# A change to a kernel

A Trainium2 kernel in raw Bass. Each change is traced through the code before it is run; then its result is given, and at the end why.

## The inputs

From the reference program:

~~~python
D_MODEL = 1024
BATCH = 1
SEQ = 256
DEPTH = 2
CHUNK = 64
Q_BLOCK = 128
MLA_HEADS = 8
MLA_NOPE = 64
MLA_ROPE = 32
MLA_V = 64
Q_LORA = 384
KV_LORA = 256
ROPE_THETA = 10000.0
SB_HEADS = 8
SB_DIM = 64
C_HEADS = 16
C_DIM = 64
LEFT_CHUNKS = 8
BAND = (LEFT_CHUNKS + 1) * CHUNK
REL_CLIP = 256
D_FF = -(-8 * D_MODEL // (3 * 256)) * 256
EVEN_IN = Q_LORA + KV_LORA + MLA_ROPE + 3 * SB_HEADS * SB_DIM
MIX_EVEN = MLA_HEADS * MLA_V + SB_HEADS * SB_DIM
MIX_ODD = C_HEADS * C_DIM
N_EVEN = (DEPTH + 1) // 2
N_ODD = DEPTH // 2
RMS_EPS = 1e-6
DEPTH_2 = 1
HEAD_DIM = 64
W_BR = D_MODEL // 2
N_BRANCH = 3
H_A = W_BR // HEAD_DIM
MOBA_BLOCK = 256
MOBA_TOPK = 3
MOBA_QCHUNK = 32
DIL_PAIRS = ((128, 1), (512, 4), (2048, 16))
N_DIL = len(DIL_PAIRS)
H_B = W_BR // HEAD_DIM
DIL_QCHUNK = 64
H_C = W_BR // HEAD_DIM
KV_C = 2
SWA_WINDOW = 128
N_BUCKETS = 32
REL_MAX_DIST = 2048
H_TOT = H_A + N_DIL * H_B + H_C
OFF_A = 0
OFF_B = H_A
OFF_C = H_A + N_DIL * H_B
EPS = 1e-6
def setup_inputs(seed=0):
    out = dict(first_inputs(seed))
    for name, value in second_inputs(seed + 1).items():
        if name != "x":
            out[name + "_2"] = value
    return out
def setup_inputs(seed=0):
    import zlib
    import numpy as np
    out = dict(_drawn_inputs(seed))
    spreads = {}
    factors = {'ev_g_cq': 8.0,
     'ev_g_ckv': 6.355,
     'od_rel_bias': 4.66,
     'ln_g_2': 8.0,
     'qk_g_2': 8.0,
     'sinks_2': 189.834,
     'rel_bias_2': 2.863}
    for name, (base, spread) in spreads.items():
        noise = np.random.default_rng([zlib.crc32(name.encode()), seed]).standard_normal(out[name].shape)
        drawn = base * np.exp(spread * noise) if base else spread * noise
        out[name] = __import__('jax').numpy.asarray(drawn.astype(out[name].dtype))
    for name, factor in factors.items():
        out[name] = (out[name] * factor).astype(out[name].dtype)
    return out
~~~

## The kernel

This version passes the check below. Parts that the changes do not touch are left out, as marked.

~~~python
import math
from contextlib import ExitStack
import numpy as np
import concourse.bass as bass
from concourse import mybir
P = 128
TB = 2
S = TB * P
D = 1024
KT = D // P
FF = 2816
FT = 256
# ... lines 13 to 15 left out
HD = 64
# ... lines 17 to 32 left out
        self.unit = 0
# ... lines 34 to 37 left out
        self.bank = 0
# ... lines 39 to 41 left out
        self.unit = self.unit + 1
        self.slot = (self.slot + 1) % RING
def build_program(nc, x, w_in0, g_cq, w_uq, g_ckv, w_ukv, w_out0, w_qkv, rel_band, w_out1, g_mix, g_ffn,
# ... lines 45 to 50 left out
    with ctx:
        def sb(name, shape, dt=f32):
# ... lines 53 to 58 left out
        oT_hi = sb("oT_hi", [P, KT, S], f32r)
        oT_lo = sb("oT_lo", [P, KT, S], f32r)
# ... lines 61 to 66 left out
        logit = sb("logit", [P, 3, 2, 384])
# ... lines 68 to 80 left out
        negmax8 = sb("negmax8", [P, TB, 8])
        total8 = sb("total8", [P, TB, 8])
        negmax = sb("negmax", [P, TB, 40])
        total = sb("total", [P, TB, 40])
        rtotal = sb("rtotal", [P, 2, TB, 2])
        comb = sb("comb", [P, 8, TB, 8])
        cs = comb[:, :, :, :].rearrange("p a b c -> p (a b c)").rearrange("p (b i c) -> p b i c", b=TB, i=2)
        tabT = sb("tabT", [32, 40])
# ... lines 89 to 91 left out
        flat_logit = logit[:, :, :, :].rearrange("p a b c -> p (a b c)")
# ... lines 93 to 98 left out
        keeps = [flat_bias[:, 768 * i:768 * i + 768].rearrange("p (j c) -> p j c", j=2) for i in range(2)]
# ... lines 100 to 114 left out
        onehot = flat_heads[0:32, 1792:1792 + REL]
        rel_f = flat_heads[0:40, 0:REL]
        dist_m = flat_heads[0:40, 384:384 + REL]
# ... lines 118 to 124 stand in the diff
        stream_banks = {norm: acc_banks + pair_banks if norm in (FFN0, FFN1) else turn_banks + pair_banks
# ... lines 126 to 132 stand in the diff
        gains_set = sem("gains_set")
        gains_merged = sem("gains_merged")
        consts = sem("consts")
# ... lines 136 to 138 left out
        lo_done = sem("lo_done")
        unit_used = sem("unit_used")
        blk0_done = sem("blk0_done")
        acc_read = sem("acc_read")
# ... lines 143 to 154 left out
        qkT_done = sem("qkT_done")
        qkT_read = sem("qkT_read")
        logit_done = sem("logit_done")
        logit_read = sem("logit_read")
# ... lines 159 to 161 left out
        prT_done = sem("prT_done")
        prT_act = sem("prT_act")
        prT_dve = sem("prT_dve")
        normed = sem("normed")
        out_done = sem("out_done")
        out_hi = sem("out_hi")
        out_read = sem("out_read")
# ... lines 169 to 182 left out
        def since(e, s, v):
            if isinstance(v, int) and v <= 0:
                return
            e.wait_ge(s, v)
        def key_cols(blk):
            return (slice(0, 128), slice(128, 256)) if blk == 0 else (slice(128, 384), slice(0, 256))
# ... lines 189 to 192 left out
        def _(sp):
# ... lines 194 to 278 left out
        def _(pool):
# ... lines 280 to 293 left out
            band = bias[:, 2:4, :, :].rearrange("p a b c -> p (a b) c")
# ... lines 295 to 305 left out
        def _(pe):
# ... lines 307 to 325 left out
            def chunk_unit(x_hi, x_lo, kts, width, first, last, between=None):
                pe.wait_ge(lo_done, n.unit + 1)
# ... lines 328 to 336 left out
                done.then_inc(unit_used, 1)
# ... lines 338 to 344 left out
            def proj_half(kts, blk, first, last, ahead=0):
                slot = (n.slot + ahead) % RING
                if blk == 0:
                    pe.wait_ge(lo_done, n.unit + (ahead + 1))
# ... lines 349 to 357 left out
                if blk == 1:
                    done.then_inc(unit_used, 1)
# ... lines 360 to 371 left out
            def turn_stream(norm):
# ... lines 373 to 382 left out
                n.fresh = n.bank
                n.bank = n.bank + 4
                n.h += TB
            def turn_pair(kind, t, banks=(0,)):
                qkT_ps = qk_banks[banks[t % len(banks)]]
                since(pe, qkT_read, n.turn - min(t, len(banks) - 1))
                turn_tokens(t, qkT_ps)
            def turn_tokens(t, bank):
                for i in range(4):
                    src = qkv[:, i // 2, i % 2, P * (t % 4):P * (t % 4) + P]
                    done = transpose(bank[:, P * i:P * i + P], src, ident[:, :])
                done.then_inc(qkT_done, 1)
                n.turn = n.turn + 1
            def turn_heads(tile, t, bank):
                for i in range(4):
                    done = transpose(bank[0:MLA_QK, P * i:P * i + P], tile[:, i % 2, 2 * t + i // 2, :], ident[:, :])
                done.then_inc(qkT_done, 1)
                n.turn = n.turn + 1
            def logits(kind, t, pair0, turn0):
                pe.wait_ge(qkT_read, turn0 + (t + 1))
                since(pe, logit_read, pair0 + t)
                for j in range(2):
                    if kind == "mla":
                        q, k = [tile[0:MLA_QK, t, S * j:S * j + S] for tile in (qkT, kT_mla)]
                    else:
                        q, k = [qkT[HD * j:HD * j + HD, t % 4, S * i:S * i + S] for i in range(2)]
                    mm(pair_ps[:, j, 0:128], q[:, 0:128], k[:, 0:128], start=True, stop=True)
                    done = mm(pair_ps[:, j, 128:384], q[:, 128:256], k, start=True, stop=True)
                done.then_inc(logit_done, 1)
            def turn_probs(kind, t, pair0):
                if kind == "mla" or kind == "band":
                    pe.wait_ge(normed, pair0 + (t + 1) - 4)
                else:
                    pe.wait_ge(prob_done, pair0 + (t + 1))
                since(pe, prT_act, pair0 + t)
# ... lines 418 to 442 stand in the diff
                done.then_inc(out_done, 1)
            def attention_step(kind, s, pair0, turn0, lag=1):
                if s < 4:
                    logits(kind, s, pair0, turn0)
                if lag <= s < 4 + lag:
                    turn_probs(kind, s - lag, pair0)
                if lag < s:
                    values(kind, s - lag - 1, pair0)
            def group_ready(qk, copied):
                pe.wait_ge(qk_ready, qk)
                pe.wait_ge(acc_read, copied)
# ... lines 454 to 456 left out
            def project_and_attend(widths, kind, qk, copied):
                pair0, turn0 = n.pair, n.turn
                s = 0
                for width in widths:
                    for k0 in (0, 4):
                        def between(blk, s=s):
                            if s == 0 and blk == 1:
                                group_ready(qk, copied)
                                turn_pair(kind, 0)
                            if s == 1:
                                turn_pair(kind, 1 + blk)
                            if s == 5 and blk == 1:
                                attention_step(kind, 5, pair0, turn0)
                        chunk_unit(uT_hi, uT_lo, range(k0, k0 + 4), width, k0 == 0, k0 == 4, between)
                        if s == 1:
                            turn_pair(kind, 3)
                        if s < 5:
                            attention_step(kind, s, pair0, turn0)
                        s += 1
                n.pair = pair0 + 4
            def halves(x_hi, x_lo, kts, width, first, last, between):
# ... lines 478 to 484 left out
            def output_piece(kt0, i, blk, halves=(0, 1), first=False, last=False):
                slot = (n.slot + i) % RING
                if blk == 0:
                    pe.wait_ge(lo_done, n.unit + (i + 1))
                wh, wl = [w[:, slot, :].rearrange("p (k c) -> p k c", k=2) for w in (w_hi, w_lo)]
                for k, kt in enumerate((kt0, kt0 + 1)):
                    xh, xl = oT_hi[:, kt, tokens(blk)], oT_lo[:, kt, tokens(blk)]
                    for j, (xp, wp) in enumerate(((xh, wh), (xh, wl), (xl, wh))):
                        for half in halves:
                            done = mm(acc[2 * blk + half][:, :], xp, wp[:, k, 512 * half:512 * half + 512],
                                      start=first and k == 0 and j == 0, stop=last and k == 1 and j == 2)
                return done
            def band_mixer():
                pair0, turn0, copied = n.pair, n.turn, 2 * n.chunk
                def turned(t, after):
                    def run():
                        pe.wait_ge(acc_read, copied + after)
                        since(pe, qkT_read, turn0 + t)
                        turn_tokens(t, qkT_ps[:, :])
                    return run
                def logs(t):
                    return lambda: logits("band", t, pair0, turn0)
                def probs(t):
                    return lambda: turn_probs("band", t, pair0)
                def vals(t):
                    def run():
                        pe.wait_ge(acc_read, copied + (6 if t < 4 else 12))
                        values("band", t, pair0)
                    return run
# ... lines 514 to 517 left out
                chunk_of(512, (logs(3), probs(1)), (vals(0),), (probs(2), vals(1)), (probs(3), vals(2)))
                chunk_of(512, none, (turned(4, 8), vals(3)), (turned(5, 8),), (logs(4),))
                chunk_of(512, (logs(5),), (turned(6, 10),), (turned(7, 10), probs(4)), (logs(6),))
                logs(7)()
                probs(5)()
# ... lines 523 to 547 stand in the diff
                    n.next_unit()
            def first_mixer():
                def distances():
                    pe.wait_ge(consts, CONSTS)
                    pe.wait_ge(gains_set, 2)
                    mm(acc[2][0:40, 0:REL], tabT[:, :], onehot[:, :], start=True, stop=True).then_inc(tab_done, 1)
                def stick_turns(t0, copied):
                    def run():
                        pe.wait_ge(acc_read, copied)
                        if t0 == 0:
                            pe.wait_ge(rel_ready, 1)
                        else:
                            pe.wait_ge(turned_lo, n.bank)
                        for j in range(2):
                            turn_tokens(t0 + j, side_banks[j])
                    return run
                def sb_logits(t):
                    return lambda: logits("sb", t, 0, 0)
                def sb_probs(t):
                    return lambda: turn_probs("sb", t, 0)
                def sb_values(t):
                    def run():
                        pe.wait_ge(acc_read, 10)
                        values("sb", t, 0)
                    return run
                def turn_cq():
                    pe.wait_ge(acc_read, 4)
                    pe.wait_ge(qkT_read, 2)
                    turn(lambda k, blk: cq[:, blk, P * k:P * k + P], 3, side_banks)
                def turn_ckv():
                    pe.wait_ge(acc_read, 8)
                    pe.wait_ge(qkT_read, 3)
                    turn(lambda k, blk: ckv[:, blk, P * k:P * k + P], 2, side_banks)
                def turn_queries(t):
                    def run():
                        if t < 2:
                            pe.wait_ge(qk_ready, 1)
                            pe.wait_ge(logit_read, 4)
                        turn_mla(q_mla, t, t)
                    return run
                def turn_keys(t):
# ... lines 589 to 599 stand in the diff
                chunk_of(512, none, none, (distances,), none)
                chunk_of(384, none, (stick_turns(0, 2),), (sb_logits(0),), none)
                chunk_of(512, (sb_logits(1),), none, (turn_cq,), (sb_probs(0),))
                chunk_of(288, (sb_probs(1),), (stick_turns(2, 6),), none, (sb_logits(2),))
                chunk_of(512, none, (sb_logits(3),), (turn_ckv,), none)
                pe.wait_ge(turned_lo, n.bank - 1)
                halves(oT_hi, oT_lo, range(3), 384, True, True, (none, (sb_values(0),)))
                halves(oT_hi, oT_lo, range(3), 384, True, True, ((sb_probs(2),), (sb_values(1),)))
                pe.wait_ge(turned_lo, n.bank)
                halves(uT_hi, uT_lo, range(2), 512, True, True, (none, (sb_probs(3), sb_values(2))))
                halves(uT_hi, uT_lo, range(2), 512, True, True,
                       (none, (turn_queries(0), turn_queries(1), sb_values(3))))
# ... lines 612 to 647 stand in the diff
                    n.next_unit()
            def swiglu():
                n0, b0 = n.written, n.bank
                def step_unit(c, k0):
                    pe.wait_ge(lo_done, n.unit + 1)
                    step_ps = turn_ps if isinstance(c, int) and c == 0 else pair_ps
# ... lines 654 to 659 left out
                    done.then_inc(unit_used, 1)
                    n.next_unit()
                def turn_hidden(c):
                    pe.wait_ge(u_ready, n0 + c + 1)
                    since(pe, turned_lo, b0 + c)
                    turn(lambda k, blk: hid[:, blk, P * k:P * k + P], 2, turn_banks)
                def down(c, first, last):
                    pe.wait_ge(turned_lo, b0 + c + 1)
                    proj_unit((0, 1), first, last)
                def step(c, first):
# ... lines 670 to 672 left out
                    down(c - 1, first, False)
# ... lines 674 to 676 left out
                u0 = n.unit
                with pe.Fori(2, NF) as c:
                    n.unit = u0 + (c - 2) * 3
                    step(c, False)
                n.unit = u0 + 3 * (NF - 2)
                turn_hidden(NF - 1)
                down(NF - 1, False, True)
                n.written, n.bank = n0 + NF, b0 + NF
            pe.wait_ge(tables, TABLES)
            transpose(acc[3][:, 0:GAIN_ROWS], gain_rows, ident[0:GAIN_ROWS, 0:GAIN_ROWS])
            transpose(acc[3][0:32, 64:104], tab, ident[0:40, 0:40]).then_inc(tables_T, 1)
# ... lines 688 to 706 left out
            for i in range(3):
# ... lines 708 to 711 left out
                for half in range(2):
                    if i or half:
                        chunk(uT_hi, uT_lo, KT, 512)
                    pe.wait_ge(turned_lo, n.bank)
# ... lines 716 to 719 left out
            pe.wait_ge(acc_read, n.chunk * 2)
            pe.wait_ge(turned_lo, n.bank)
# ... lines 722 to 725 left out
            pe.wait_ge(turned_lo, n.bank)
# ... lines 727 to 729 left out
        def _(act):
# ... lines 731 to 753 left out
            def round_unit(ahead=2, width=UNIT):
# ... lines 755 to 757 left out
                activation(w_hi[:, slot, 0:width], w_raw[:, slot, 0:width], ACT.Copy).then_inc(hi_done, 1)
            def raw_target(n, ahead):
                return n.raw_base + ((n.raw_local + ahead) // RING + 1) * 32
            def slot_step(width=UNIT, ahead_exists=True):
                if ahead_exists:
                    round_unit(2, width)
                n.next_unit()
                n.raw_local += 1
# ... lines 766 to 769 left out
            def split_banks(dst, kt0, nkt, banks, norm=None):
                for k0 in range(0, nkt, 2):
                    m = min(2, nkt - k0)
                    act.wait_ge(turned, n.bank + 1)
# ... lines 774 to 811 left out
            def copy_block(blk, copies):
                if blk == 0:
                    act.wait_ge(blk0_done, n.chunk + 1)
                else:
                    act.wait_ge(unit_used, n.unit)
                for i, (dst, src, func, scale) in enumerate(copies):
                    done = activation(dst, src, func, scale=scale)
                done.then_inc(acc_read, 1)
# ... lines 820 to 823 left out
            def plain(dst, width=512):
                return lambda blk: [(dst(blk), acc[blk][:, 0:width], ACT.Copy, scale_of(blk))]
            def copy_pair(kind, t, pair0, banks=(0,)):
                qkT_ps = qk_banks[banks[t % len(banks)]]
                act.wait_ge(qkT_done, n.turn + 1)
                if kind == "last":
                    activation(qkT[:, t, 0:S], qkT_ps[:, 0:S], ACT.Copy, scale=g_now[:, 0:1])
                    activation(qkT[:, t, S:2 * S], qkT_ps[:, S:2 * S], ACT.Copy,
                               scale=g_now[:, 1:2]).then_inc(qkT_read, 1)
                else:
                    activation(qkT[:, t, :], qkT_ps[:, :], ACT.Copy).then_inc(qkT_read, 1)
                n.turn = n.turn + 1
            def keep_odds(t):
                odds, keep = logit[:, t % 3, :, :], keeps[t % 2]
                act.wait_ge(logit_read, t + 1)
                link(activation(odds, odds, ACT.Exp, scale=HD ** -0.5))
                since(act, prob_done, t - 1)
                link(activation(keep, odds, ACT.Ln, bias=1.0))
# ... lines 842 to 848 stand in the diff
                        head = slice(2 * (t % 4) + j, 2 * (t % 4) + j + 1)
                        done = activation(pr[:, j, cols], pr[:, j, cols], ACT.Exp,
                                          bias=negmax8[:, blk, head], accum_out=total8[:, blk, head])
                done.then_inc(prob_done, 1)
# ... lines 853 to 864 stand in the diff
                    copy_probs(s - 2, pair0)
            def project(chunks, prefetch=(UNIT,) * 6):
                s = 0
                later = None
                for done in chunks:
                    for _ in range(2):
# ... lines 871 to 876 left out
            def project_and_attend(chunks, kind, head0=0, gains=None, prefetch=(UNIT,) * 6, after={}, kt0=None):
                pair0 = n.pair
                if kind == "last":
                    link(activation(g_now[:, :], g_col[:, bass.ds(gains, 2)], ACT.Copy))
                later = None
                for s in range(6):
# ... lines 883 to 887 left out
                    for t in ((0,), (1, 2))[s] if s < 2 else ():
                        copy_pair(kind, t, pair0)
                    attention_step(kind, s, pair0, head0, kt0)
                    if s == 1:
                        copy_pair(kind, 3, pair0)
# ... lines 893 to 904 left out
            def heads_copy(half):
                def run(blk):
                    dst = qkv[:, 0:2, blk, 256 * half:256 * half + 256]
                    copy_part(blk, [(dst, acc[blk][:, :].rearrange("p (i c) -> p i c", i=2), ACT.Copy,
                                     scale_of(blk))])
                return run
            def v_copy(blk):
                copy_part(blk, [(qkv[:, 2, blk, :], acc[blk][:, :], ACT.Copy, scale_of(blk))])
            def turned_copy(dst, bank):
                act.wait_ge(qkT_done, n.turn + 1)
                activation(dst, bank[0:dst.shape[0], :], ACT.Copy).then_inc(qkT_read, 1)
                n.turn = n.turn + 1
            def band_mixer():
                pair0 = n.pair
                def turned(t):
                    turned_copy(qkT[:, t % 4, :], qkT_ps[:, :])
                def exps(t):
                    exponentiate("band", t, pair0, 0)
# ... lines 923 to 929 stand in the diff
                copy(0)
                copy(1)
# ... lines 932 to 978 left out
                probs(5)
                slot_step()
# ... lines 981 to 993 stand in the diff
                def ckv_copy(blk):
                    copy_part(blk, [(ckv[:, blk, :], acc[blk][:, 0:256], ACT.Copy, scale_of(blk)),
                                    (k_rot[:, blk, :], acc[blk][:, 256:288], ACT.Copy, scale_of(blk))])
                def uq_copy(i):
                    def run(blk):
                        copy_part(blk, [(q_mla[:, blk, 4 * i:4 * i + 4, :].rearrange("p n c -> p (n c)"),
                                         acc[blk][:, 0:384], ACT.Copy, scale_of(blk))])
                    return run
                def ukv_copy(i):
                    def run(blk):
                        src = acc[blk][:, :].rearrange("p (n c) -> p n c", c=128)
                        copy_part(blk, [(k_mla[:, blk, 4 * i:4 * i + 4, 0:HD], src[:, :, 0:HD], ACT.Copy, scale_of(blk)),
                                        (v_mla[:, blk, 256 * i:256 * i + 256].rearrange("p (n c) -> p n c", c=HD),
                                         src[:, :, HD:128], ACT.Copy, scale_of(blk))])
                    return run
                def mla_copy(i):
                    turned_copy((qkT, kT_mla)[i // 4][0:MLA_QK, i % 4, :], mla_banks[i])
# ... lines 1011 to 1023 left out
                for t in range(2):
                    turned_copy(qkT[:, t, :], side_banks[t])
# ... lines 1026 to 1033 left out
                split_banks(oT_hi, 0, 3, side_banks, CQ)
# ... lines 1035 to 1040 left out
                for t in range(2, 4):
                    turned_copy(qkT[:, t, :], side_banks[t - 2])
# ... lines 1043 to 1051 left out
                split_banks(uT_hi, 0, 2, side_banks, CKV)
                v_copy(0)
                v_copy(1)
                act.wait_ge(rel_stored, 16)
                scaled_by(CQ)
# ... lines 1057 to 1104 stand in the diff
                        since(act, qkT_done, n.turn)
                    else:
                        since(act, out_done, n.used)
                    copy_chunk(plain(lambda blk: qkv[:, i, blk, :]))
                return done
            def head_norm(i):
                since(act, summed, n.sums)
                act.wait_ge(acc_read, n.chunk * 2)
# ... lines 1113 to 1115 left out
            def head_root():
                act.wait_ge(summed, n.sums)
                root_of(stat[:, 0, :], stat[:, 4, :], stat[:, 2, :], HD)
# ... lines 1119 to 1125 left out
            def window_kv():
                since(act, qkT_done, n.turn)
                since(act, out_done, n.used)
                def copies(blk):
                    def four(dst, c0):
                        return (dst.rearrange("p (g r d) -> p g r d", g=2, r=4),
                                acc[blk][:, c0:c0 + 128].rearrange("p (g d) -> p g d", g=2)
                                .unsqueeze(2).broadcast_to([P, 2, 4, HD]), ACT.Copy, scale_of(blk))
# ... lines 1134 to 1138 left out
            def swiglu():
                n0, b0 = n.written, n.bank
                def gate(c):
                    act.wait_ge(unit_used, n.unit)
# ... lines 1143 to 1179 left out
            activation(gain_T[:, :], acc[3][:, 0:GAIN_ROWS], ACT.Copy).then_inc(gains_set, 1)
            activation(tabT[:, :], acc[3][0:32, 64:104], ACT.Copy).then_inc(gains_set, 1)
# ... lines 1182 to 1221 left out
            def sigmoid():
                act.wait_ge(acc_read, n.chunk * 2)
# ... lines 1224 to 1240 left out
            def gate_exponentials(step):
                since(act, swish_done, 3) if step == 0 else act.wait_ge(gated, step)
# ... lines 1243 to 1268 left out
        def _(dve):
# ... lines 1270 to 1277 left out
            def split_unit(ahead=2, width=UNIT):
                slot = (n.slot + ahead) % RING
                dve.wait_ge(hi_done, n.unit + (ahead + 1))
                v.tensor_tensor(w_lo[:, slot, 0:width], w_raw[:, slot, 0:width],
                                w_hi[:, slot, 0:width].bitcast(f32), ALU.subtract).then_inc(lo_done, 1)
            def slot_step(width=UNIT, ahead_exists=True):
                if ahead_exists:
                    split_unit(2, width)
                n.next_unit()
            def split_banks(hi, lo, kt0, nkt, banks, norm=None):
                for k0 in range(0, nkt, 2):
                    m = min(2, nkt - k0)
                    dve.wait_ge(turned_hi, n.bank + 1)
# ... lines 1291 to 1308 left out
            def row_scales(norm, width, times=None):
                n.squares = n.squares + 2
                dve.wait_ge(squared, n.squares)
                sums, a, y, t, _, y1, minus, twice = [norms[:, norm, i, :] for i in range(8)]
                sharpen(sums, a, y, t, width)
                if times is not None:
# ... lines 1315 to 1318 left out
            def latent_scales():
                n.squares = n.squares + 4
                dve.wait_ge(squared, n.squares)
                sums, a, y, t, _, y1 = [norms[:, CQ:CKV + 1, i, :] for i in range(6)]
# ... lines 1323 to 1328 left out
            def add_projection():
                n.proj += 1
                for blk in range(TB):
                    if blk == 0:
                        dve.wait_ge(proj_done, n.proj)
                    else:
                        dve.wait_ge(unit_used, n.unit)
                    for half in range(2):
                        c = slice(512 * half, 512 * half + 512)
                        done = v.tensor_tensor(h[:, blk, c], acc[2 * blk + half][:, :], h[:, blk, c], ALU.add)
# ... lines 1339 to 1347 stand in the diff
                    done = v.scalar_tensor_tensor(pr[:, :, cols][:, :, ::-1], pair_ps[:, :, cols][:, :, ::-1], scale,
                                                  bias_of(t, mask_cols), ALU.mult, ALU.add)
                done.then_inc(logit_read, 1)
                dve.wait_ge(logit_read, pair0 + (t + 1))
                for blk in range(TB):
                    done = v.tensor_reduce(negmax8[:, blk, 2 * (t % 4):2 * (t % 4) + 2], pr[:, :, key_cols(blk)[0]],
                                           op=ALU.max, axis=AX.X, negate=True)
                done.then_inc(max_done, 1)
            def stick_odds(t):
                pr = logit[:, t % 3, :, :]
                dve.wait_ge(logit_done, t + 1)
                since(dve, prT_done, t - 2)
                for blk in range(TB):
                    cols, mask_cols = key_cols(blk)
                    done = v.scalar_tensor_tensor(pr[:, :, cols], pair_ps[:, :, cols], STICK_TOP,
                                                  m_strict[:, mask_cols].unsqueeze(1).broadcast_to(
                                                      [P, 2, mask_cols.stop - mask_cols.start]), ALU.min, ALU.add)
                done.then_inc(logit_read, 1)
            def stick_left(t):
                dve.wait_ge(keep_done, t + 1)
                for blk in range(TB):
                    cols = key_cols(blk)[0]
                    width = cols.stop - cols.start
                    for j in range(2):
                        done = v.tensor_tensor_scan(sticks[t % 2][:, j, cols][:, ::-1], keeps[t % 2][:, j, cols][:, ::-1],
                                                    ones[:, 0:width], 1.0, ALU.mult, ALU.mult)
                link(done)
            def stick_weights(t):
                pr = logit[:, t % 3, :, :]
                v.tensor_tensor(pr, pr, sticks[t % 2], ALU.mult).then_inc(prob_done, 1)
# ... lines 1378 to 1394 stand in the diff
                o = out_ps[:, 0:S].rearrange("p (b n d) -> p b n d", b=TB, n=2)
                v.tensor_scalar_mul(heads[:, :, bass.ds(head0 + 2 * t, 2), :], o, 1.0).then_inc(out_read, 1)
                if t == 3:
                    v.tensor_copy(negmax[:, :, bass.ds(head0, 8)], negmax8[:, :, :])
                    v.tensor_copy(total[:, :, bass.ds(head0, 8)], total8[:, :, :])
            def attention_step(kind, s, pair0, head0, bias_of):
                if s < 4:
                    maxima(kind, s, pair0, head0, bias_of)
                if 1 <= s < 5:
                    copy_probs(s - 1, pair0)
                if kind == "last" and 2 <= s:
                    token_outputs(s - 2, pair0, head0)
            def band_mixer():
                pair0 = n.pair
                def table(t, cols):
                    return bias[:, 2 + t // 4, 2 * (t % 4):2 * (t % 4) + 2, back(cols)]
# ... lines 1411 to 1421 stand in the diff
                tops(0)
                tops(1)
                norm(0)
# ... lines 1425 to 1438 left out
                probs(3)
                outs(2)
                slot_step()
# ... lines 1442 to 1450 stand in the diff
                tops(6)
                tops(7)
                probs(5)
                norm(6)
                slot_step()
# ... lines 1456 to 1468 stand in the diff
                    slot_step(prefetch[s])
                    if s in after_unit:
                        after_unit[s]()
                    if s in done:
                        done[s]()
            def project_and_attend(units, kind, head0=0, bias_of=None, done={}, prefetch=(UNIT,) * 6, after_unit={}):
                for s in range(6):
# ... lines 1476 to 1479 left out
                    attention_step(kind, s, n.pair, head0, bias_of)
# ... lines 1481 to 1483 left out
            def head_sums():
# ... lines 1485 to 1487 left out
                v.tensor_reduce(stat[:, 0, :], square[:, :, :].rearrange("p b (n d) -> p (b n) d", d=HD),
                                op=ALU.add, axis=AX.X).then_inc(summed, 1)
            def head_norm(i):
                def run():
                    dve.wait_ge(summed, n.sums)
                    sharpen(stat[:, 0, :], stat[:, 1, :], stat[:, 2, :], stat[:, 3, :], HD)
                    q = qkv[:, i, :, :].rearrange("p b (n d) -> p (b n) d", d=HD)
                    v.tensor_tensor(q, q, stat[:, 2, :].unsqueeze(2).broadcast_to([P, 16, HD]), ALU.mult)\
# ... lines 1496 to 1506 left out
            def first_mixer():
# ... lines 1508 to 1515 left out
                def query_turns():
                    dve.wait_ge(acc_read, 14)
                    x = q_mla[:, :, :, HD:MLA_QK]
# ... lines 1519 to 1523 left out
                v.tensor_tensor(rel_f, acc[2][0:40, 0:REL], dist_m, ALU.add).then_inc(rel_ready, 1)
# ... lines 1525 to 1535 left out
                split_banks(oT_hi, oT_lo, 0, 3, side_banks, CQ)
# ... lines 1537 to 1547 left out
                split_banks(uT_hi, uT_lo, 0, 2, side_banks, CKV)
                slot_step(1152)
                latent_scales()
# ... lines 1551 to 1588 stand in the diff
                n0, b0, e0 = n.handed, n.bank, n.exps
                def gate(c):
                    dve.wait_ge(gate_exp, e0 + c + 1)
                    step_ps = turn_ps if isinstance(c, int) and c == 0 else pair_ps
# ... lines 1593 to 1598 left out
                    since(dve, turned, b0 + c)
                    v.tensor_tensor(hid, up_ps, hid_g, ALU.mult).then_inc(u_ready, 1)
                def split_hidden(c):
                    dve.wait_ge(turned_hi, b0 + c + 1)
                    lo, hi = [t[:, 0:2, :].rearrange("p k t -> p (k t)") for t in (oT_lo, oT_hi)]
                    v.tensor_tensor(lo, turn_ps[:, 0, :], hi.bitcast(f32), ALU.subtract).then_inc(turned_lo, 1)
# ... lines 1605 to 1614 left out
                u0, own0 = n.unit, own[0]
                with dve.Fori(2, NF) as c:
                    n.unit = u0 + (c - 2) * 3
                    own[0] = own0 + (c - 2)
                    step(c)
                n.unit, own[0] = u0 + 3 * (NF - 2), own0 + NF - 2
                split_hidden(NF - 1)
                slot_step()
                n.handed, n.bank, n.exps = n0 + NF, b0 + NF, e0 + NF
# ... lines 1624 to 1732 left out
            for i in range(3):
                split_banks(oT_hi, oT_lo, 4 * (i % 2), 4, turn_banks)
                for half in range(2):
# ... lines 1736 to 1748 left out
                    dve.wait_ge(acc_read, 68 + 4 * step)
# ... lines 1750 to 1781 left out
def kernel(**inputs):
# ... lines 1783 to 1786 left out
    first = {"w_in0": "ev_w_in", "g_cq": "ev_g_cq", "w_uq": "ev_w_uq", "g_ckv": "ev_g_ckv", "w_ukv": "ev_w_ukv",
# ... lines 1788 to 1802 left out
~~~

## The check

Each version is built for the chip and then run in the instruction-level simulator with its race detector on. The run must end, and the outputs must be finite and agree with the reference within bounds. A version can fail by a data race, a semaphore race, a deadlock, NaN or inf, wrong values, a read of memory that it has not written, or a refusal by the build. The simulator fills memory that was never written with NaN and refuses most reads of bytes that still belong to an earlier tile. The race detector takes semaphore waits and drains, with what follows from them, as order. Queue order serves between TensorE's matmuls and transposes, except in the row-tile case below; on another engine it does not order a compute instruction's write after an earlier compute instruction's read, whatever the distance. It also counts as data races, when nothing orders them, two engines on one PSUM bank and 32-partition quadrant, reads included; two matmuls from different row tiles of one tiling mode into one bank and quadrant; and two Pool instructions in which different Q7 cores both read or both write the same 16 partitions, the cores being counted from each operand's start partition. A wait on an engine's compute instruction covers its earlier compute instructions. Most reads of SBUF or PSUM bytes last written under another tensor's name are refused, padding included.

## Change 1, to the kernel above

~~~diff
--- before.py
+++ after.py
@@ -118,7 +118,7 @@
         acc = [ctx.enter_context(nc.psum_tensor(f"acc{i}", [P, 512], f32)) for i in range(4)]
         pair_ps = ctx.enter_context(nc.psum_tensor("pair_ps", [P, 2, 512], f32))
         turn_ps = ctx.enter_context(nc.psum_tensor("turn_ps", [P, 2, 512], f32))
-        qkT_ps, out_ps = acc[2], acc[3]
+        qkT_ps, out_ps = acc[2], acc[3][:, :]
         turn_banks = [turn_ps[:, 0, :], turn_ps[:, 1, :]]
         pair_banks = [pair_ps[:, 0, :], pair_ps[:, 1, :]]
         acc_banks = [acc[0][:, :], acc[1][:, :]]
@@ -126,7 +126,13 @@
                         for norm in (MIX0, FFN0, MIX1, FFN1, LN2)}
         qk_banks = [qkT_ps[:, :]] + acc_banks
         side_banks = [acc[2][:, :], acc[3][:, :]]
-        mla_banks = [pair_banks[0], pair_banks[1], side_banks[0], pair_banks[0], pair_banks[1]] + [side_banks[0]] * 3
+        mla_banks = [pair_banks[0], pair_banks[1], side_banks[0], pair_banks[0], pair_banks[1],
+                     turn_banks[0], turn_banks[1], turn_banks[0]]
+        mla_probs = [logit[:, t, :, :] for t in range(3)] + [keeps[0]]
+        def probs_of(kind, t):
+            return mla_probs[t] if kind == "mla" else logit[:, t % 3, :, :]
+        def out_bank(kind, t):
+            return pair_banks[t % 2] if kind == "mla" or (kind == "band" and t > 3) else out_ps
         x_loaded = sem("x_loaded")
         tables = sem("tables")
         tables_T = sem("tables_T")
@@ -418,25 +424,26 @@
                 since(pe, prT_dve, pair0 + t)
                 for j in range(2):
                     for i in range(3):
-                        done = transpose(turn_ps[:, j, P * i:P * i + P], logit[:, t % 3, j, P * i:P * i + P],
+                        done = transpose(turn_ps[:, j, P * i:P * i + P], probs_of(kind, t)[:, j, P * i:P * i + P],
                                          ident[:, :])
                 done.then_inc(prT_done, 1)
             def values(kind, t, pair0):
                 pe.wait_ge(prT_act, pair0 + (t + 1))
                 pe.wait_ge(prT_dve, pair0 + (t + 1))
-                since(pe, out_read, pair0 + t)
+                bank = out_bank(kind, t)
+                since(pe, out_read, pair0 + t if bank is out_ps else pair0 + t - 1)
                 for j in range(2):
                     c0 = P * (t % 4) + HD * j
                     v0, v1 = [(v_mla[:, blk, c0:c0 + HD] if kind == "mla" else qkv[:, 2, blk, c0:c0 + HD])
                               for blk in range(TB)]
                     pr = prT[:, t % 2, j, :]
                     if kind != "last":
-                        o = out_ps[HD * j:HD * j + HD, 0:S]
+                        o = bank[HD * j:HD * j + HD, 0:S]
                         mm(o[:, 0:128], v0, pr[:, 0:128], start=True, stop=True)
                         mm(o[:, 128:256], v0, pr[:, 128:256], start=True, stop=False)
                         done = mm(o[:, 128:256], v1, pr[:, 256:384], start=False, stop=True)
                         continue
-                    o0, o1 = out_ps[:, HD * j:HD * j + HD], out_ps[:, P + HD * j:P + HD * j + HD]
+                    o0, o1 = bank[:, HD * j:HD * j + HD], bank[:, P + HD * j:P + HD * j + HD]
                     mm(o0, pr[:, 0:128], v0, start=True, stop=True)
                     mm(o1, pr[:, 128:256], v0, start=True, stop=False)
                     done = mm(o1, pr[:, 256:384], v1, start=False, stop=True)
@@ -523,25 +530,22 @@
                 pe.wait_ge(out_read, pair0 + 4)
                 pe.wait_ge(qkT_read, turn0 + 8)
                 pe.wait_ge(lo_done, n.unit + 1)
-                output_piece(0, 0, 1, (0,), first=True)
-                pe.wait_ge(acc_read, copied + 12)
-                output_piece(0, 0, 0, first=True)
+                output_piece(0, 0, 1, first=True)
+                pe.wait_ge(logit_read, pair0 + 8)
                 vals(4)()
                 probs(6)()
-                output_piece(2, 1, 0)
+                output_piece(0, 0, 0, first=True).then_inc(unit_used, 1)
                 vals(5)()
                 probs(7)()
-                output_piece(2, 1, 1, (0,))
+                output_piece(2, 1, 0)
                 vals(6)()
+                output_piece(2, 1, 1).then_inc(unit_used, 1)
+                vals(7)()
                 pe.wait_ge(out_read, pair0 + 6)
                 output_piece(4, 2, 0)
-                vals(7)()
+                output_piece(4, 2, 1).then_inc(unit_used, 1)
                 n.pair = pair0 + 8
-                output_piece(4, 2, 1, (0,))
                 pe.wait_ge(out_read, n.pair)
-                output_piece(0, 0, 1, (1,), first=True).then_inc(unit_used, 1)
-                output_piece(2, 1, 1, (1,)).then_inc(unit_used, 1)
-                output_piece(4, 2, 1, (1,)).then_inc(unit_used, 1)
                 output_piece(6, 3, 0, last=True).then_inc(proj_done, 1)
                 output_piece(6, 3, 1, last=True).then_inc(unit_used, 1)
                 for _ in range(4):
@@ -589,11 +593,16 @@
                     pe.wait_ge(acc_read, 16 if t < 2 else 18)
                     turn_mla(k_mla, t, 4 + t)
                 def turn_mla(tile, t, i):
-                    before = {3: 1, 4: 2, 5: 3, 6: 6, 7: 7}
+                    before = {3: 1, 4: 2, 7: 6}
                     if i in before:
                         pe.wait_ge(qkT_read, 4 + before[i])
                     turn_heads(tile, t, mla_banks[i])
                 order = (4, 6, 0, 2)
+                def turn_probs_and_values(t):
+                    if t == 0:
+                        pe.wait_ge(logit_read, 8)
+                    values("mla", t, 4)
+                    turn_probs("mla", t + 1, 4)
                 def out_piece(i, blk, halves=(0, 1), first=False, last=False):
                     return output_piece(order[i], i, blk, halves, first, last)
                 none = ()
@@ -612,36 +621,33 @@
                 turn_queries(2)()
                 turn_queries(3)()
                 turn_keys(0)
-                pe.wait_ge(acc_read, 18)
-                pe.wait_ge(out_read, 2)
-                out_piece(0, 0, first=True)
+                pe.wait_ge(lo_done, n.unit + 1)
+                pe.wait_ge(out_read, 4)
+                pe.wait_ge(qkT_read, 4 + 3)
+                out_piece(0, 1, first=True)
                 turn_keys(1)
                 logits("mla", 0, 4, 8)
-                pe.wait_ge(out_read, 4)
-                out_piece(1, 0)
+                pe.wait_ge(acc_read, 18)
+                out_piece(0, 0, first=True).then_inc(unit_used, 1)
                 turn_keys(2)
                 logits("mla", 1, 4, 8)
+                out_piece(1, 0, (0,))
                 turn_keys(3)
+                logits("mla", 2, 4, 8)
+                out_piece(1, 0, (1,))
                 pe.wait_ge(qkT_read, 12)
-                out_piece(0, 1, (0,), first=True)
                 turn_probs("mla", 0, 4)
-                logits("mla", 2, 4, 8)
-                out_piece(1, 1, (0,))
-                values("mla", 0, 4)
-                turn_probs("mla", 1, 4)
                 logits("mla", 3, 4, 8)
-                values("mla", 1, 4)
-                turn_probs("mla", 2, 4)
+                out_piece(1, 1).then_inc(unit_used, 1)
+                turn_probs_and_values(0)
+                turn_probs_and_values(1)
                 pe.wait_ge(out_read, 6)
                 out_piece(2, 0)
-                values("mla", 2, 4)
-                turn_probs("mla", 3, 4)
+                turn_probs_and_values(2)
+                out_piece(2, 1).then_inc(unit_used, 1)
                 values("mla", 3, 4)
                 n.pair = 8
                 pe.wait_ge(out_read, 8)
-                out_piece(0, 1, (1,), first=True).then_inc(unit_used, 1)
-                out_piece(1, 1, (1,)).then_inc(unit_used, 1)
-                out_piece(2, 1).then_inc(unit_used, 1)
                 out_piece(3, 0, last=True).then_inc(proj_done, 1)
                 out_piece(3, 1, last=True).then_inc(unit_used, 1)
                 for _ in range(4):
@@ -842,7 +848,7 @@
                 activation(keep, keep, ACT.Exp, scale=-1.0).then_inc(keep_done, 1)
             def exponentiate(kind, t, pair0, head0):
                 act.wait_ge(max_done, pair0 + (t + 1) - 4)
-                pr = logit[:, t % 3, :, :]
+                pr = probs_of(kind, t)
                 for blk in range(TB):
                     cols = key_cols(blk)[0]
                     for j in range(2):
@@ -853,12 +859,12 @@
             def copy_probs(t, pair0):
                 act.wait_ge(prT_done, pair0 + (t + 1))
                 activation(prT[:, t % 2, 0, :], turn_ps[:, 0, 0:384], ACT.Copy).then_inc(prT_act, 1)
-            def round_outputs(t, pair0, kt0):
+            def round_outputs(kind, t, pair0, kt0):
                 act.wait_ge(out_done, pair0 + (t + 1))
-                activation(oT_hi[:, kt0 + t, :], out_ps[:, 0:S], ACT.Copy).then_inc(out_hi, 1)
+                activation(oT_hi[:, kt0 + t, :], out_bank(kind, t)[:, 0:S], ACT.Copy).then_inc(out_hi, 1)
             def attention_step(kind, s, pair0, head0, kt0=None):
                 if kt0 is not None and 3 <= s:
-                    round_outputs(s - 3, pair0, kt0)
+                    round_outputs(kind, s - 3, pair0, kt0)
                 if 1 <= s < 5:
                     exponentiate(kind, s - 1, pair0, head0)
                 if 2 <= s:
@@ -923,7 +929,7 @@
                 def probs(t):
                     copy_probs(t, pair0)
                 def outs(t):
-                    round_outputs(t, pair0, 0)
+                    round_outputs("band", t, pair0, 0)
                 slot_step()
                 slot_step()
                 copy = heads_copy(0)
@@ -981,13 +987,14 @@
                 exps(7)
                 outs(4)
                 probs(6)
+                slot_step()
                 outs(5)
                 probs(7)
                 outs(6)
+                slot_step()
                 outs(7)
                 n.pair = pair0 + 8
-                for _ in range(3):
-                    slot_step()
+                slot_step()
             def first_mixer():
                 def cq_copy(blk):
                     copy_part(blk, [(cq[:, blk, :], acc[blk][:, 0:384], ACT.Copy, scale_of(blk))])
@@ -1057,48 +1064,51 @@
                 slot_step(1024)
                 copy = uq_copy(0)
                 copy(0)
-                round_outputs(0, 0, 4)
+                round_outputs("sb", 0, 0, 4)
                 copy(1)
                 slot_step(1024)
                 copy_probs(2, 0)
                 copy = uq_copy(1)
                 copy(0)
-                round_outputs(1, 0, 4)
+                round_outputs("sb", 1, 0, 4)
                 copy(1)
                 n.norm = CKV
                 slot_step()
                 copy = ukv_copy(0)
                 copy(0)
                 copy_probs(3, 0)
-                round_outputs(2, 0, 4)
+                round_outputs("sb", 2, 0, 4)
                 copy(1)
                 slot_step()
                 copy = ukv_copy(1)
                 copy(0)
                 mla_copy(0)
                 mla_copy(1)
-                round_outputs(3, 0, 4)
+                round_outputs("sb", 3, 0, 4)
+                mla_copy(2)
                 copy(1)
-                for i in range(2, 5):
-                    mla_copy(i)
-                slot_step()
-                for i in range(5, 8):
-                    mla_copy(i)
+                mla_copy(3)
+                mla_copy(4)
+                slot_step()
+                mla_copy(5)
                 exponentiate("mla", 0, 4, 0)
+                mla_copy(6)
+                mla_copy(7)
                 exponentiate("mla", 1, 4, 0)
+                exponentiate("mla", 2, 4, 0)
                 copy_probs(0, 4)
-                exponentiate("mla", 2, 4, 0)
-                round_outputs(0, 4, 0)
+                slot_step()
+                exponentiate("mla", 3, 4, 0)
+                round_outputs("mla", 0, 4, 0)
                 copy_probs(1, 4)
-                exponentiate("mla", 3, 4, 0)
-                round_outputs(1, 4, 0)
+                round_outputs("mla", 1, 4, 0)
                 copy_probs(2, 4)
-                round_outputs(2, 4, 0)
+                slot_step()
+                round_outputs("mla", 2, 4, 0)
                 copy_probs(3, 4)
-                round_outputs(3, 4, 0)
+                round_outputs("mla", 3, 4, 0)
                 n.pair = 8
-                for _ in range(3):
-                    slot_step()
+                slot_step()
             def copy_qkv(i):
                 def done():
                     if i < 2:
@@ -1339,9 +1349,9 @@
                     done.then_inc(h_ready, 1)
                 n.h += 2
             def maxima(kind, t, pair0, head0, bias_of):
-                pr = logit[:, t % 3, :, :]
+                pr = probs_of(kind, t)
                 dve.wait_ge(logit_done, pair0 + (t + 1))
-                since(dve, prT_done, pair0 + max(t - 2, 0))
+                since(dve, prT_done, pair0 + max(t - 2, 0) if kind != "mla" else pair0)
                 scale = (MLA_QK if kind == "mla" else HD) ** -0.5
                 for blk in range(TB):
                     cols, mask_cols = key_cols(blk)
@@ -1378,17 +1388,17 @@
             def copy_probs(t, pair0):
                 dve.wait_ge(prT_done, pair0 + (t + 1))
                 v.tensor_copy(prT[:, t % 2, 1, :], turn_ps[:, 1, 0:384]).then_inc(prT_dve, 1)
-            def normalise(t, pair0):
+            def normalise(kind, t, pair0):
                 dve.wait_ge(prob_done, pair0 + (t + 1))
                 link(v.reciprocal(rtotal[:, t % 2, :, :], total8[:, :, 2 * (t % 4):2 * (t % 4) + 2]))
                 for blk in range(TB):
                     for j in range(2):
-                        pr = logit[:, t % 3, j, key_cols(blk)[0]]
+                        pr = probs_of(kind, t)[:, j, key_cols(blk)[0]]
                         done = v.tensor_scalar_mul(pr, pr, rtotal[:, t % 2, blk, j:j + 1])
                 done.then_inc(normed, 1)
-            def outputs(t, pair0, kt0):
+            def outputs(kind, t, pair0, kt0):
                 dve.wait_ge(out_hi, pair0 + (t + 1))
-                v.tensor_tensor(oT_lo[:, kt0 + t, :], out_ps[:, 0:S],
+                v.tensor_tensor(oT_lo[:, kt0 + t, :], out_bank(kind, t)[:, 0:S],
                                 oT_hi[:, kt0 + t, :].bitcast(f32), ALU.subtract).then_inc(out_read, 1)
             def token_outputs(t, pair0, head0):
                 dve.wait_ge(out_done, pair0 + (t + 1))
@@ -1411,11 +1421,11 @@
                 def tops(t):
                     maxima("band", t, pair0, None, table)
                 def norm(t):
-                    normalise(t, pair0)
+                    normalise("band", t, pair0)
                 def probs(t):
                     copy_probs(t, pair0)
                 def outs(t):
-                    outputs(t, pair0, 0)
+                    outputs("band", t, pair0, 0)
                 for _ in range(4):
                     slot_step()
                 dve.wait_ge(band_ready, 1)
@@ -1442,9 +1452,9 @@
                 outs(3)
                 slot_step()
                 tops(4)
+                norm(4)
                 slot_step()
                 tops(5)
-                norm(4)
                 norm(5)
                 probs(4)
                 slot_step()
@@ -1456,13 +1466,14 @@
                 norm(7)
                 outs(4)
                 probs(6)
+                slot_step()
                 outs(5)
                 probs(7)
                 outs(6)
+                slot_step()
                 outs(7)
                 n.pair = pair0 + 8
-                for _ in range(3):
-                    slot_step()
+                slot_step()
                 add_projection()
             def project(done, prefetch=(UNIT,) * 6, after_unit={}):
                 for s in range(6):
@@ -1551,38 +1562,39 @@
                 dve.wait_ge(rel_stored, 16)
                 key_turns()
                 slot_step(1024)
-                outputs(0, 0, 4)
+                outputs("sb", 0, 0, 4)
                 copy_probs(2, 0)
                 slot_step(1024)
-                outputs(1, 0, 4)
+                outputs("sb", 1, 0, 4)
                 query_turns()
                 slot_step()
                 copy_probs(3, 0)
-                outputs(2, 0, 4)
-                slot_step()
-                outputs(3, 0, 4)
+                outputs("sb", 2, 0, 4)
+                slot_step()
+                outputs("sb", 3, 0, 4)
                 slot_step()
                 mask = lambda t, cols: m_chunk[:, back(cols)].unsqueeze(1).broadcast_to(
                     [P, 2, cols.stop - cols.start])
                 maxima("mla", 0, 4, 0, mask)
                 maxima("mla", 1, 4, 0, mask)
-                normalise(0, 4)
+                normalise("mla", 0, 4)
                 maxima("mla", 2, 4, 0, mask)
+                normalise("mla", 1, 4)
                 copy_probs(0, 4)
-                normalise(1, 4)
-                outputs(0, 4, 0)
                 maxima("mla", 3, 4, 0, mask)
                 copy_probs(1, 4)
-                normalise(2, 4)
-                outputs(1, 4, 0)
+                normalise("mla", 2, 4)
+                outputs("mla", 0, 4, 0)
+                slot_step()
                 copy_probs(2, 4)
-                normalise(3, 4)
-                outputs(2, 4, 0)
+                outputs("mla", 1, 4, 0)
+                normalise("mla", 3, 4)
+                slot_step()
                 copy_probs(3, 4)
-                outputs(3, 4, 0)
+                outputs("mla", 2, 4, 0)
+                outputs("mla", 3, 4, 0)
                 n.pair = 8
-                for _ in range(3):
-                    slot_step()
+                slot_step()
                 n.qk = 1
                 add_projection()
             def swiglu(norm):
~~~

### Trace

1. Hunks, in diff order.
- Setup: `out_ps` becomes the AP `acc[3][:, :]`. `mla_banks` 5..7 move from acc[2] to turn_ps 0,1,0. New `mla_probs` (logit 0..2, then `keeps[0]`), `probs_of` and `out_bank` (pair_ps for mla and for band t>3).
- PE `turn_probs`/`values`: operands come from these helpers; the `out_read` wait drops by one in the pair banks.
- PE band tail: pieces reordered, a `logit_read` wait added, `unit_used` raised earlier.
- PE `turn_mla`: waits {3:1, 4:2, 7:6}. PE first_mixer tail: reordered.
- ACT: `exponentiate`, `round_outputs`, band tail and mla tail; slot steps spread out.
- DVE: `maxima`, `normalise`, `outputs`, band `norm(4)` earlier, both tails.

2. Does `bank is out_ps` work? `out_bank` returns the same `out_ps` object, so identity holds for sb, last and band t<4. `out_ps[:, 0:S]` in `token_outputs` slices an AP legally. The helpers come after `logit`, `keeps` and `pair_banks` are defined.

3. Band tail on PE, with U the first output unit. The waits `out_read` pair0+4 and `qkT_read` turn0+8 free acc[3] and acc[2]. `output_piece(0, 0, 1, first=True)` then opens groups in both. Every later `values` goes to pair_ps, so no other `start=True` clears those bits. Its kt 0,1 were completed by outs(0), outs(1). Piece (0,0,0) needs acc[0], acc[1]: `vals(4)` has already waited for `acc_read` copied+12.

4. Can vals(4) hit logits still in pair_ps? `pe.wait_ge(logit_read, pair0 + 8)` means DVE has read all eight. To get there, tops(7) needs `prT_done` pair0+5 (probs(4)) and `logit_done` pair0+8 (logs(7)), both issued before this wait. It is reachable.

5. Reuse of the pair banks: vals(4) bank 0, vals(5) bank 1, vals(6) bank 0 after `out_read` pair0+5, vals(7) bank 1 after pair0+6. DVE raises `out_read` after `out_hi`, so both readers are finished. The ACT and DVE reads of one bank are serial through `out_hi`; the next output is in the other bank. kt 4,5 wait for pair0+6, and kt 6,7 for n.pair.

6. Slot steps in the band tail. The remaining three are U+1..U+3, which round and split U+3..U+5. ACT's first follows probs(6); PE raises `unit_used` for U immediately after probs(6). The second follows outs(6); PE raises U+1 after vals(6), before vals(7). The third follows outs(7), when U+2 needs only pair0+6. Even a ring of three slots has no cycle here. Piece 2 needs unit U+2, split in step U, already behind DVE.

7. Does DVE `norm(4)` ahead of a slot step stop PE? The steps after it are U-2, U-1, U, so units up to U-1 are already split, which covers both units of the last chunk. exps(4) needs only tops(4). ACT's exact place for exps(4) is left out; no printed dependence makes it wait for tops(5) or that split. `rtotal[:, 0]` is rewritten after norm(2) read it, but DVE's own `logit_read` wait in tops(4) covers the earlier instructions.

8. MLA transposes. Index 2 uses acc[2]; 3 uses pair 0 after `qkT_read` 5; 4 uses pair 1 after 6; 5 and 6 use turn 0 and 1; 7 uses turn 0 after 10, meaning 5 has been read. Who last read turn_ps before 5? sb probabilities 3, and `sb_values(3)` waited for `prT_act` and `prT_dve` 4. Probabilities 0 enter turn_ps only after `qkT_read` 12. The dropped waits for 5 and 6 are not missed.

9. First piece: `out_piece(0, 1, first=True)` writes acc[2], acc[3] after `qkT_read` 7 and `out_read` 4. ACT now does `mla_copy(2)` before `copy(1)`; PE's `turn_queries(2)` needs nothing from copy(1), so 7 is reached. out_piece(0,0) waits for `acc_read` 18, which frees acc[0], acc[1].

10. MLA logits. logits 0 needs `qkT_read` 9: index 4 copied, and pair 0 and 1 both read. logits 1 needs 10 and `logit_read` 5; logits 2 needs 11 and 6; logits 3 needs 12 and 7. ACT runs 5, exp 0, 6, 7, exp 1, exp 2. exp 0 needs only maxima 0. DVE maxima 2 comes before normalise 1, and copy_probs 0 needs `prT_done` 5, which PE gives ahead of logits 3. Then maxima 3 raises `logit_read` to 8 and values 0 may start.

11. MLA tail. ACT's step V+1 needs unit V, released by out_piece(0,0); V+2 needs out_piece(1,1), issued before values 0. PE waits for `out_read` 6: DVE outputs 1 follows copy_probs 2, whose transpose PE issues before that wait. turn_probs 3 needs `normed` 4; DVE normalise 3 follows outputs 1 and exp 3. values 2 waits for `out_read` 5, values 3 for 6. ACT's and DVE's final copies follow `prT_done` 8. No cycle. prT half 0 is rewritten after `prT_done` 7, behind values 0 on PE; the Trainium skill says matmuls complete in program order.

12. `rtotal` in mla: normalise 2 follows copy_probs(1), whose `prT_done` 6 implies `normed` 2; normalise 3 follows likewise. The RAW on the scalar keeps its `link`.

13. Probability buffers. `since(dve, prT_done, pair0)` waits for 4, so the sb readers of logit 0..2 are gone. Tile 3 goes to `keeps[0]`, last used by sb t=2; `stick_left` ends in `link(done)`, and `keep_done` covers ACT. Both column ranges, 0:128 and 128:384, are written before the transpose of all 384. Band tile 0 rewrites logit 0 only after `prT_done` 8.

14. Could a load into bias[:, 0:2] land on `keeps[0]` during mla tile 3? The load and its wait are in left-out lines. Band data is in bias[:, 2:4], disjoint from it. No printed line shows a conflict.

15. Legality: the values output keeps partitions 64j and 256 columns in one bank; DVE takes one PSUM input. After each mixer, PE waited for `out_read` 8 or n.pair before its last piece, so later users of pair_ps are ordered.

16. Nothing printed fails. The riskiest new access is values 0 writing the logit banks, closed by `pe.wait_ge(logit_read, 8)`; the residual doubt is the unseen load beside `keeps[0]`. The forecast is a pass.

Verdict before the run: it passes the check (chance of passing: 80 in 100).

### Result

The version passed the check. It also gave the right result on a Trainium2 chip.

## Why change 1 passed

A near version failed with a data race:

~~~text
PsumBankConflict: PSUM bank conflict (core 0): PE WRITE(turn_ps) and the earlier Activation READ(turn_ps) both use PSUM bank 6, partitions 0-31, and nothing orders them: the earlier instruction is Activation instruction #118 and engine PE is only synchronized with Activation instructions through #117.
Prior Instruction I-4298 : ACT Activation wait:S[qkT_done]>=12 out=[dt.float32@bias_set+5888:[[8192, 96], [1, 512]]] in=[dt.float32@turn_ps_set:[[1024, 96], [1, 512]], 0, 1, 0] func=ActivationFunctionType.Copy  update:S[qkT_read]++1
[cut]
~~~

From that version to this one:

~~~diff
--- before.py
+++ after.py
@@ -636,4 +636,5 @@
                 logits("mla", 2, 4, 8)
                 out_piece(1, 0, (1,))
+                pe.wait_ge(qkT_read, 12)
                 turn_probs("mla", 0, 4)
                 logits("mla", 3, 4, 8)
@@ -1093,9 +1094,9 @@
                 exponentiate("mla", 0, 4, 0)
                 mla_copy(6)
-                slot_step()
                 mla_copy(7)
                 exponentiate("mla", 1, 4, 0)
                 exponentiate("mla", 2, 4, 0)
                 copy_probs(0, 4)
+                slot_step()
                 exponentiate("mla", 3, 4, 0)
                 round_outputs("mla", 0, 4, 0)
@@ -1576,5 +1577,4 @@
                     [P, 2, cols.stop - cols.start])
                 maxima("mla", 0, 4, 0, mask)
-                slot_step()
                 maxima("mla", 1, 4, 0, mask)
                 normalise("mla", 0, 4)
@@ -1586,4 +1586,5 @@
                 normalise("mla", 2, 4)
                 outputs("mla", 0, 4, 0)
+                slot_step()
                 copy_probs(2, 4)
                 outputs("mla", 1, 4, 0)
~~~

The place most exposed is the handover of `turn_ps` half 0. The change moves mla transpose 7 onto it (`turn_banks[0]`), and ACT's `mla_copy(7)` reads it. PE then overwrites the same half in `turn_probs("mla", 0, 4)`. That call's own waits do not reach the copy: `normed` 1 goes back through `exponentiate("mla", 0, 4, 0)`, which ACT issues before `mla_copy(7)`, and `prT_act` and `prT_dve` 4 belong to the sb tiles. `logits("mla", 2, 4, 8)` waits only for `qkT_read` 11. The line that keeps it right is `pe.wait_ge(qkT_read, 12)`, directly before `turn_probs`.

The near version lacks that line. Its message names the ACT copy with `wait:S[qkT_done]>=12` on 96 partitions and 512 columns: four sb turns plus eight mla turns make 12, so it is `mla_copy(7)`. PE was synchronized only through ACT #117, one short of the copy. The PE instruction is not named; it is likely the first transpose of `turn_probs` 0. `logits` 3 has its own wait for 12, but comes after that write. The rule, that two engines on one PSUM bank and quadrant need an order, is in the message and on the PSUM skill page. The moved `slot_step()` calls do not supply this order.

The trace in hindsight. Step 8 decided it: "Probabilities 0 enter turn_ps only after `qkT_read` 12" closes exactly the race that the near version shows, though without spelling out that the other waits of `turn_probs` fall short. Step 10's counts of 9, 10, 11 and 12 for the four `logits` calls recount correctly, and so do the `out_read` values in steps 5 and 11. Step 16 ranked `values` 0 in the logit banks as the riskiest access; that one is closed by `pe.wait_ge(logit_read, 8)`. Step 6 reasoned about ring waits inside `round_unit` that are left out, and step 14 left the load beside `keeps[0]` open for the same reason. The pass shows no fault there in the simulator, and the chip run gave the right result.

To carry over. When a PSUM transpose target moves into a bank that another stage reuses, check that the next TensorE write waits for the last copy out of that bank, by count, and not merely for an earlier copy or a semaphore from another chain.
